# RMSNorm with gamma over 16384 rows of 512 floats

A Trainium2 kernel in Tile, and a series of changes to it. Each change is traced through the code, then its result is given.

The 16384 rows are cut into four tiles of 128 partitions by 32 rows, held in three SBUF slots; tile 3 reuses `slots[0]` after tile 0. Nine groups are processed in the order of `groups`: ScalarE squares the next group's rows, VectorE sums them, and ScalarE and VectorE form the inverse root mean square. Within a group GpSimd finishes the last `share` rows, while ScalarE scales the first `mine` rows and VectorE multiplies these by gamma, all in place. `transfers` then issues loads and stores on the `nc.sync` queue. Tile orders overlapping accesses by read and write dependencies in the order of the code, and `times_gamma` drops its own waits on the instructions in `before_scale`, because ScalarE's scaling of the same rows stands behind them.

## The reference

~~~python
import numpy as np
def setup_inputs():
    batch, seq, dim = 16, 1024, 512
    return {
        "x": np.random.randn(batch, seq, dim).astype(np.float32),
        "gamma": np.ones(dim, dtype=np.float32),
    }
def reference(x: np.ndarray, gamma: np.ndarray) -> np.ndarray:
    eps = 1e-5
    rms = np.sqrt(np.mean(x ** 2, axis=-1, keepdims=True) + eps)
    return (x / rms * gamma).astype(np.float32)
import numpy as _np_drawn
_drawn = setup_inputs
def setup_inputs():
    _np_drawn.random.seed(118808517)
    return _drawn()
~~~

## The kernel

This version passes the check below.

~~~python
from contextlib import ExitStack
import concourse.bass as bass
import concourse.tile as tile
from concourse import bass_utils, mybir
from concourse._compat import with_exitstack
@with_exitstack
def kernel_body(
    ctx: ExitStack,
    tc: tile.TileContext,
    x: bass.AP,
    gamma: bass.AP,
    out: bass.AP,
):
    nc = tc.nc
    P = nc.NUM_PARTITIONS
    eps = 1e-5
    fp32 = mybir.dt.float32
    AF = mybir.ActivationFunctionType
    OP = mybir.AluOpType
    xf = x.flatten_outer_dims()
    of = out.flatten_outer_dims()
    N, D = xf.shape
    R = 32
    assert N == 4 * P * R
    xv = xf.rearrange("(t p r) d -> t p r d", p=P, r=R)
    ov = of.rearrange("(t p r) d -> t p r d", p=P, r=R)
    ctx.enter_context(tc.manual_schedule())
    nc.scalar.addr_align(128, offset=0, max_nops=0)
    const = ctx.enter_context(tc.tile_pool(name="const", bufs=1))
    stats = ctx.enter_context(tc.tile_pool(name="stats", bufs=9))
    psum = ctx.enter_context(tc.tile_pool(name="psum", bufs=1, space=bass.MemoryType.PSUM))
    slots = [const.tile([P, R, D], fp32, name=f"slot{i}") for i in range(3)]
    before_scale = []
    def load(t, slot, r0, r1):
        dma = nc.sync.dma_start(out=slots[slot][:, r0:r1], in_=xv[t][:, r0:r1])
        before_scale.append((slot, r0, r1, dma))
    def store(t, slot, r0, r1):
        dma = nc.sync.dma_start(out=ov[t][:, r0:r1], in_=slots[slot][:, r0:r1])
        before_scale.append((slot, r0, r1, dma))
    gamma_row = const.tile([1, D], fp32)
    pieces = (0, 128, 224, 320, 416, D)
    load(0, 0, 0, 1)
    load(0, 0, 1, 8)
    for c0, c1 in zip(pieces, pieces[1:]):
        nc.sync.dma_start(out=gamma_row[:, c0:c1], in_=gamma.unsqueeze(0)[:, c0:c1])
    load(0, 0, 8, 16)
    load(0, 0, 16, 32)
    load(1, 1, 0, 16)
    ones_col = const.tile([1, P], fp32)
    nc.gpsimd.memset(ones_col, 1.0)
    gamma_psum = psum.tile([P, 1, D], fp32, name="gamma_psum")
    nc.tensor.matmul(gamma_psum[:, 0], ones_col, gamma_row, start=True, stop=True)
    gamma_b = const.tile([P, 1, D], fp32)
    eps_t = const.tile([P, 1], fp32)
    nc.gpsimd.memset(eps_t, eps)
    table = const.tile([P, 1], fp32)
    nc.scalar.activation(out=table, in_=eps_t, func=AF.Sqrt)
    groups = [
        (0, 0, 7, (7,), 3),
        (0, 7, 9, (9,), 5),
        (0, 16, 16, (7, 9), 7),
        (1, 0, 16, (7, 9), 7),
        (1, 16, 16, (7, 5, 4), 7),
        (2, 0, 16, (7, 5, 4), 7),
        (2, 16, 16, (7, 5, 4), 7),
        (3, 0, 16, (7, 5, 4), 7),
        (3, 16, 16, (7, 5, 4), 3),
    ]
    slot_of = [0, 1, 2, 0]
    def square_sums(ss, t, g, r, m, k):
        if m == 9:
            sq = slots[2][:, 23:32, :]
        else:
            home, name, most = ((psum, "sq_psum", 7), (const, "sq_sbuf", 5))[k % 2]
            sq = home.tile([P, most, D], fp32, name=name)
        rows = slots[slot_of[t]][:, g + r : g + r + m, :]
        nc.scalar.activation(out=sq[:, :m], in_=rows, func=AF.Square)
        nc.vector.tensor_reduce(
            out=ss[:, r : r + m, 0], in_=sq[:, :m], axis=mybir.AxisListType.X, op=OP.add
        )
    def inverse_rms(ss, n):
        nc.scalar.activation(out=ss[:, :n, 0], in_=ss[:, :n, 0], func=AF.Sqrt, bias=eps_t, scale=1.0 / D)
        nc.vector.reciprocal(out=ss[:, :n, 0], in_=ss[:, :n, 0])
        return ss
    def scale_by_pool(rstd, t, g, n, share):
        part = slots[slot_of[t]][:, g + n - share : g + n, :]
        by_row = rstd[:, n - share : n].to_broadcast([P, share, D])
        nc.gpsimd.tensor_tensor(out=part, in0=part, in1=by_row, op=OP.mult)
        last = nc.gpsimd.tensor_tensor(
            out=part, in0=part, in1=gamma_b.to_broadcast([P, share, D]), op=OP.mult
        )
        before_scale.append((slot_of[t], g + n - share, g + n, last))
    def scale(rstd, t, g, r0, r1):
        x = slots[slot_of[t]]
        for r in range(r0, r1):
            nc.scalar.activation(out=x[:, g + r, :], in_=x[:, g + r, :], func=AF.Copy, scale=rstd[:, r])
    def times_gamma(t, g, r0, r1):
        part = slots[slot_of[t]][:, g + r0 : g + r1, :]
        scaled = nc.vector.tensor_tensor(
            out=part, in0=part, in1=gamma_psum.to_broadcast([P, r1 - r0, D]), op=OP.mult
        )
        for slot, b0, b1, earlier in before_scale:
            if slot == slot_of[t] and b0 < g + r1 and g + r0 < b1:
                tc.declare_no_dep(scaled.ins, earlier.ins, reason="ScalarE waited for it before it scaled these rows")
    def transfers(t, g):
        if (t, g) == (0, 0):
            store(0, 0, 0, 1)
            load(1, 1, 16, 32)
            store(0, 0, 1, 2)
            load(2, 2, 0, 23)
        elif (t, g) == (0, 16):
            store(0, 0, 2, 3)
            load(2, 2, 23, 32)
            store(0, 0, 3, 16)
            store(0, 0, 16, 32)
            load(3, 0, 0, 16)
            load(3, 0, 16, 32)
        elif (t, g) == (1, 16):
            store(1, 1, 0, 32)
        elif (t, g) == (2, 16):
            store(2, 2, 0, 32)
        elif (t, g) == (3, 0):
            store(3, 0, 0, 16)
        elif (t, g) == (3, 16):
            store(3, 0, 16, 32)
    def pieces_of(group):
        t, g, n, pieces, share = group
        ss = stats.tile([P, 16, 1], fp32, name="ss")
        r = 0
        todo = []
        for k, m in enumerate(pieces):
            todo.append((ss, t, g, r, m, k))
            r += m
        return ss, todo
    ss, todo = pieces_of(groups[0])
    for piece in todo:
        square_sums(*piece)
    rstd = inverse_rms(ss, groups[0][2])
    nc.scalar.copy(out=gamma_b[:, 0], in_=gamma_psum[:, 0])
    for k, group in enumerate(groups):
        t, g, n, pieces, share = group
        mine = n - share
        half = (mine + 1) // 2
        ahead = groups[k + 1 :][:1]
        ss, todo = pieces_of(ahead[0]) if ahead else (None, [])
        scale_by_pool(rstd, t, g, n, share)
        for piece in todo[:2]:
            square_sums(*piece)
        scale(rstd, t, g, 0, half)
        for piece in todo[2:]:
            square_sums(*piece)
        scale(rstd, t, g, half, mine)
        times_gamma(t, g, 0, mine)
        transfers(t, g)
        for nxt in ahead:
            rstd = inverse_rms(ss, nxt[2])
_INS = ['x', 'gamma']
_OUTS = [((16, 1024, 512), 'float32')]
def kernel(**inputs):
    import numpy as _np
    import concourse.bacc as _bacc
    import concourse.tile as _tile
    from concourse import mybir as _mybir
    from concourse.bass_utils import run_bass_kernel_spmd as _run
    nc = _bacc.Bacc("TRN2", target_bir_lowering=False, num_devices=1)
    arrays, args = {}, []
    for name in _INS:
        a = _np.ascontiguousarray(inputs[name])
        if a.dtype.kind in "iu":
            a = a.astype(_np.int64)
        arrays[f"in_{name}_dram"] = a
        args.append(nc.dram_tensor(f"in_{name}_dram", a.shape, _mybir.dt.from_np(a.dtype), kind="ExternalInput").ap())
    for i, (shape, dtype) in enumerate(_OUTS):
        dt = _mybir.dt.from_np(_np.dtype(dtype))
        args.append(nc.dram_tensor(f"out_{i}_dram", shape, dt, kind="ExternalOutput").ap())
    with _tile.TileContext(nc) as tc:
        kernel_body(tc, *args)
    r = _run(nc, [arrays], core_ids=[0])
    got = tuple(r.results[0][f"out_{i}_dram"] for i in range(len(_OUTS)))
    return got[0]
~~~

## The check

Each version is built for the chip and then run in the instruction-level simulator with its race detector on. The run must end, and the outputs must be finite and agree with the reference within bounds. A version can fail by a data race (a PSUM bank conflict among them), a semaphore race, a deadlock, NaN or inf, wrong values, a read of memory that it has not written, or a refusal by the build. The simulator fills memory that was never written with NaN and refuses most reads of bytes that still belong to an earlier tile. Tile gives a tile its slot at its first write; tiles of one tag take their slots in the order in which the code first writes them, while other ready work may be reordered; a deadlock over slots is found when the kernel is built.

## Change 1, to the kernel above

~~~diff
--- before.py
+++ after.py
@@ -34,6 +34,10 @@
     def load(t, slot, r0, r1):
         dma = nc.sync.dma_start(out=slots[slot][:, r0:r1], in_=xv[t][:, r0:r1])
         before_scale.append((slot, r0, r1, dma))
+    def load_flat(c0, c1, p0, p1):
+        into = slots[0].rearrange("p r d -> p (r d)")[p0:p1, c0:c1]
+        dma = nc.sync.dma_start(out=into, in_=xv[0].rearrange("p r d -> p (r d)")[p0:p1, c0:c1])
+        before_scale.append((0, 0, 8, dma))
     def store(t, slot, r0, r1):
         dma = nc.sync.dma_start(out=ov[t][:, r0:r1], in_=slots[slot][:, r0:r1])
         before_scale.append((slot, r0, r1, dma))
@@ -104,19 +108,20 @@
                 tc.declare_no_dep(scaled.ins, earlier.ins, reason="ScalarE waited for it before it scaled these rows")
     def transfers(t, g):
         if (t, g) == (0, 0):
+            load(1, 1, 16, 32)
             store(0, 0, 0, 1)
-            load(1, 1, 16, 32)
-            store(0, 0, 1, 2)
             load(2, 2, 0, 23)
+        elif (t, g) == (0, 7):
+            store(0, 0, 1, 16)
         elif (t, g) == (0, 16):
-            store(0, 0, 2, 3)
+            store(0, 0, 16, 32)
             load(2, 2, 23, 32)
-            store(0, 0, 3, 16)
-            store(0, 0, 16, 32)
             load(3, 0, 0, 16)
+        elif (t, g) == (1, 0):
+            store(1, 1, 0, 1)
             load(3, 0, 16, 32)
         elif (t, g) == (1, 16):
-            store(1, 1, 0, 32)
+            store(1, 1, 1, 32)
         elif (t, g) == (2, 16):
             store(2, 2, 0, 32)
         elif (t, g) == (3, 0):
~~~

The change defines an uncalled `load_flat`, regroups tile 0's stores after groups (0, 0), (0, 7) and (0, 16), and splits off tile 1's first row. Two things are to be checked: whether `store(0, 0, 1, 16)` follows every VectorE and GpSimd write to those rows, and whether each load of tile 3 into `slots[0]` waits for all stores of the rows it overwrites.

Before `transfers(0, 7)` the code has issued both groups of tile 0's first half. Group (0, 0) has `n` 7 and `share` 3: VectorE finishes rows 0–3 and GpSimd rows 4–6. Group (0, 7) has `n` 9 and `share` 5: VectorE finishes rows 7–10 and GpSimd rows 11–15. All four final writes precede `store(0, 0, 1, 16)`, which reads their rows, so Tile makes it wait for both engines. With `store(0, 0, 0, 1)` and `store(0, 0, 16, 32)` all 32 rows reach `out`.

`load(3, 0, 0, 16)` follows the stores of row 0 and rows 1–15, and `load(3, 0, 16, 32)`, now in group (1, 0), follows `store(0, 0, 16, 32)`. The Trainium skill's "DMA: Bandwidth & Descriptors" has a dependent DMA wait for the earlier one's completion semaphore. Tile's write-after-read dependencies supply those waits.

`store(1, 1, 0, 1)` follows group (1, 0), whose VectorE product covers rows 0–8; `store(1, 1, 1, 32)` follows group (1, 16). Tile 1 is complete. The uncalled `load_flat` issues nothing.

Verdict: it passes the check.

Result: the version passed the check.

## Change 2, to the kernel above

~~~diff
--- before.py
+++ after.py
@@ -34,8 +34,8 @@
     def load(t, slot, r0, r1):
         dma = nc.sync.dma_start(out=slots[slot][:, r0:r1], in_=xv[t][:, r0:r1])
         before_scale.append((slot, r0, r1, dma))
-    def store(t, slot, r0, r1):
-        dma = nc.sync.dma_start(out=ov[t][:, r0:r1], in_=slots[slot][:, r0:r1])
+    def store(t, slot, r0, r1, queue=nc.sync):
+        dma = queue.dma_start(out=ov[t][:, r0:r1], in_=slots[slot][:, r0:r1])
         before_scale.append((slot, r0, r1, dma))
     gamma_row = const.tile([1, D], fp32)
     pieces = (0, 128, 224, 320, 416, D)
@@ -109,14 +109,13 @@
             store(0, 0, 1, 2)
             load(2, 2, 0, 23)
         elif (t, g) == (0, 16):
-            store(0, 0, 2, 3)
             load(2, 2, 23, 32)
-            store(0, 0, 3, 16)
+            store(0, 0, 6, 16)
             store(0, 0, 16, 32)
             load(3, 0, 0, 16)
             load(3, 0, 16, 32)
         elif (t, g) == (1, 16):
-            store(1, 1, 0, 32)
+            store(1, 1, 4, 32)
         elif (t, g) == (2, 16):
             store(2, 2, 0, 32)
         elif (t, g) == (3, 0):
@@ -150,6 +149,8 @@
         for piece in todo[2:]:
             square_sums(*piece)
         scale(rstd, t, g, half, mine)
+        if (t, g) == (2, 0):
+            store(1, 1, 0, 4, nc.scalar)
         times_gamma(t, g, 0, mine)
         transfers(t, g)
         for nxt in ahead:
~~~

The change starts two `nc.sync` stores at later rows, removes the single-row store of row 2, and stores tile 1 rows 0–3 from `nc.scalar` in group (2, 0). Two things are to be checked: whether `store(1, 1, 0, 4, nc.scalar)` reads rows that `times_gamma` has finished, and whether the stores from `slots[0]` together write every row of tile 0 to `out`.

Group (1, 0) has `n` 16 and `share` 7, so its `times_gamma` writes rows 0–8 of `slots[1]` on VectorE. `store(1, 1, 0, 4, nc.scalar)` is issued in group (2, 0), two trips later, and reads rows 0–3, so Tile makes ScalarE's queue wait for that product. Slot 1 serves tile 1 alone, so the rows are not overwritten. `store(1, 1, 4, 32)` covers the other 28 rows. This place holds.

Tile 0's stores are now `store(0, 0, 0, 1)` and `store(0, 0, 1, 2)` in group (0, 0), and `store(0, 0, 6, 16)` and `store(0, 0, 16, 32)` in group (0, 16). They name row 0, row 1, rows 6–15 and rows 16–31: 1 + 1 + 10 + 16 = 28 of 32. Rows 2–3 were finished by VectorE and rows 4–5 by GpSimd in group (0, 0), but `load(3, 0, 0, 16)` then replaces them in `slots[0]` without a copy having been made.

Row r of partition p in tile 0 is flat row 32p + r, so `out` lacks rows 2–5 of every run of 32, beginning at batch 0, position 2. The simulator has NaN in them.

Verdict: it produces NaN or inf.

Result: the version produced NaN or inf.

~~~text
output 0 (16, 1024, 512): relative error nan (under 2e-2 is asked for); farthest at (0, 2, 0): nan for -0.9577125310897827; 262144 of 8388608 elements are not finite
~~~

## Change 3, to the kernel above

~~~diff
--- before.py
+++ after.py
@@ -34,8 +34,8 @@
     def load(t, slot, r0, r1):
         dma = nc.sync.dma_start(out=slots[slot][:, r0:r1], in_=xv[t][:, r0:r1])
         before_scale.append((slot, r0, r1, dma))
-    def store(t, slot, r0, r1):
-        dma = nc.sync.dma_start(out=ov[t][:, r0:r1], in_=slots[slot][:, r0:r1])
+    def store(t, slot, r0, r1, queue=nc.sync):
+        dma = queue.dma_start(out=ov[t][:, r0:r1], in_=slots[slot][:, r0:r1])
         before_scale.append((slot, r0, r1, dma))
     gamma_row = const.tile([1, D], fp32)
     pieces = (0, 128, 224, 320, 416, D)
@@ -104,15 +104,12 @@
                 tc.declare_no_dep(scaled.ins, earlier.ins, reason="ScalarE waited for it before it scaled these rows")
     def transfers(t, g):
         if (t, g) == (0, 0):
-            store(0, 0, 0, 1)
             load(1, 1, 16, 32)
-            store(0, 0, 1, 2)
             load(2, 2, 0, 23)
         elif (t, g) == (0, 16):
-            store(0, 0, 2, 3)
+            store(0, 0, 6, 16)
+            store(0, 0, 16, 32)
             load(2, 2, 23, 32)
-            store(0, 0, 3, 16)
-            store(0, 0, 16, 32)
             load(3, 0, 0, 16)
             load(3, 0, 16, 32)
         elif (t, g) == (1, 16):
@@ -146,10 +143,16 @@
         scale_by_pool(rstd, t, g, n, share)
         for piece in todo[:2]:
             square_sums(*piece)
+        if (t, g) == (0, 7):
+            store(0, 0, 0, 2, nc.scalar)
         scale(rstd, t, g, 0, half)
         for piece in todo[2:]:
             square_sums(*piece)
         scale(rstd, t, g, half, mine)
+        if (t, g) == (0, 16):
+            store(0, 0, 2, 6, nc.scalar)
+        elif (t, g) == (2, 0):
+            store(1, 1, 0, 4, nc.scalar)
         times_gamma(t, g, 0, mine)
         transfers(t, g)
         for nxt in ahead:
~~~

The change issues stores of tile 0 rows 0–5 and tile 1 rows 0–3 from `nc.scalar` inside groups (0, 7), (0, 16) and (2, 0), and reorders the `nc.sync` transfers. Two things are to be checked: whether `load(3, 0, 0, 16)` waits for every store of the rows it overwrites, and whether stores in different queues that name the same `out` rows are ordered and carry equal values.

Group (0, 0) finishes rows 0–3 on VectorE and rows 4–6 on GpSimd. `store(0, 0, 0, 2, nc.scalar)` comes in group (0, 7) and `store(0, 0, 2, 6, nc.scalar)` in group (0, 16), both after those writes; `store(0, 0, 6, 16)` and `store(0, 0, 16, 32)` complete the 32 rows. All stand before `load(3, 0, 0, 16)` in the code and read the slot it overwrites, so Tile makes the load wait for the completion of the three that touch rows 0–15, whichever queue issued them. It replaces no row still to be copied.

Rows 0–3 of tile 1 are stored twice: by `store(1, 1, 0, 32)` after group (1, 16) and by `store(1, 1, 0, 4, nc.scalar)` in group (2, 0). Tile records a write-after-write dependency between them, and `tc.declare_no_dep` drops waits of `scaled.ins`, VectorE's product, so this one stands. In both, rows 0–3 have `times_gamma` of group (1, 0) as their last writer, in a slot no later tile uses, so they carry equal values. The scalar store waits only on work issued earlier, which closes no circle.

Verdict: it passes the check.

Result: the version passed the check.
